# A change to a kernel

A Trainium2 kernel in raw Bass. Each change is traced through the code before it is run; then its result is given, and at the end why.

## The inputs

From the reference program:

~~~python
D_MODEL = 2048
BATCH = 1
SEQ = 256
DEPTH = 2
CHUNK = 64
QBLOCK = 128
N_MIXERS = 2
N_SB_LAYERS = (DEPTH + 1) // 2
N_ML_LAYERS = DEPTH // 2
EPS = 1e-6
SB_HEADS = 16
SB_HEAD_DIM = D_MODEL // SB_HEADS
SB_WIDTH = SB_HEADS * SB_HEAD_DIM
ML_HEADS = 8
ML_QK_DIM = (D_MODEL // 2) // ML_HEADS
ML_V_DIM = D_MODEL // ML_HEADS
ML_QK_WIDTH = ML_HEADS * ML_QK_DIM
ML_V_WIDTH = ML_HEADS * ML_V_DIM
ML_IN_WIDTH = 2 * ML_QK_WIDTH + 2 * ML_V_WIDTH + 2 * ML_HEADS
N_GROUPS = 4
EXPERTS_PER_GROUP = 8
N_EXPERTS = N_GROUPS * EXPERTS_PER_GROUP
TOP_K = 2
EXPERT_FF = D_MODEL // 8
kernel_name = "hybrid_stickbreaking_mlstm_hmoe"
_drawn_inputs = setup_inputs
def setup_inputs(seed: int = 0) -> dict:
    key = jax.random.key(seed)
    ks = jax.random.split(key, 20)
    f32 = jnp.float32
    nrm = lambda k, shape, scale: jax.random.normal(k, shape, f32) * scale
    x = nrm(ks[0], (BATCH, SEQ, D_MODEL), 1.0)
    norm_mix = 1.0 + nrm(ks[1], (DEPTH, D_MODEL), 0.01)
    norm_ffn = 1.0 + nrm(ks[2], (DEPTH, D_MODEL), 0.01)
    norm_final = 1.0 + nrm(ks[3], (D_MODEL,), 0.01)
    sb_w_in = nrm(ks[4], (N_SB_LAYERS, D_MODEL, 3 * SB_WIDTH), D_MODEL ** -0.5)
    sb_w_out = nrm(ks[5], (N_SB_LAYERS, SB_WIDTH, D_MODEL), SB_WIDTH ** -0.5)
    ml_w_in = nrm(ks[6], (N_ML_LAYERS, D_MODEL, ML_IN_WIDTH), D_MODEL ** -0.5)
    ml_b_i = nrm(ks[7], (N_ML_LAYERS, ML_HEADS), 0.1)
    ml_b_f = jnp.linspace(3.0, 6.0, ML_HEADS, dtype=f32)[None, :] + nrm(ks[8], (N_ML_LAYERS, ML_HEADS), 0.1)
    ml_g_head = 1.0 + nrm(ks[9], (N_ML_LAYERS, ML_V_WIDTH), 0.01)
    ml_w_out = nrm(ks[10], (N_ML_LAYERS, ML_V_WIDTH, D_MODEL), ML_V_WIDTH ** -0.5)
    moe_w_group = nrm(ks[11], (DEPTH, D_MODEL, N_GROUPS), D_MODEL ** -0.5)
    moe_b_group = nrm(ks[12], (DEPTH, N_GROUPS), 0.01)
    moe_w_expert = nrm(ks[13], (DEPTH, D_MODEL, N_EXPERTS), D_MODEL ** -0.5)
    moe_b_expert = nrm(ks[14], (DEPTH, N_EXPERTS), 0.01)
    moe_w1 = nrm(ks[15], (DEPTH, N_EXPERTS, D_MODEL, EXPERT_FF), D_MODEL ** -0.5)
    moe_w3 = nrm(ks[16], (DEPTH, N_EXPERTS, D_MODEL, EXPERT_FF), D_MODEL ** -0.5)
    moe_w2 = nrm(ks[17], (DEPTH, N_EXPERTS, EXPERT_FF, D_MODEL), EXPERT_FF ** -0.5)
    return {"x": x, "norm_mix": norm_mix, "norm_ffn": norm_ffn, "norm_final": norm_final,
            "sb_w_in": sb_w_in, "sb_w_out": sb_w_out,
            "ml_w_in": ml_w_in, "ml_b_i": ml_b_i, "ml_b_f": ml_b_f, "ml_g_head": ml_g_head,
            "ml_w_out": ml_w_out,
            "moe_w_group": moe_w_group, "moe_b_group": moe_b_group,
            "moe_w_expert": moe_w_expert, "moe_b_expert": moe_b_expert,
            "moe_w1": moe_w1, "moe_w3": moe_w3, "moe_w2": moe_w2}
def setup_inputs(seed=0):
    import zlib
    import numpy as np
    out = dict(_drawn_inputs(seed))
    spreads = {}
    factors = {'norm_final': 34.599,
     'ml_b_i': 64.0,
     'ml_g_head': 13.208,
     'moe_b_group': 2.768,
     'moe_b_expert': 2.706}
    for name, (base, spread) in spreads.items():
        noise = np.random.default_rng([zlib.crc32(name.encode()), seed]).standard_normal(out[name].shape)
        drawn = base * np.exp(spread * noise) if base else spread * noise
        out[name] = __import__('jax').numpy.asarray(drawn.astype(out[name].dtype))
    for name, factor in factors.items():
        out[name] = (out[name] * factor).astype(out[name].dtype)
    return out
~~~

## The kernel

This version passes the check below. Parts that the changes do not touch are left out, as marked.

~~~python
from contextlib import ExitStack
import numpy as np
import concourse.bass as bass
from concourse import mybir
F32 = mybir.dt.float32
F32R = mybir.dt.float32r
I32 = mybir.dt.int32
ALU = mybir.AluOpType
ACT = mybir.ActivationFunctionType
AX = mybir.AxisListType.X
P = 128
D = 2048
T = 256
TB = T // P
KT = D // P
# ... lines 16 to 18 left out
GROUPS, PER_GROUP = 4, 8
EXPERTS = GROUPS * PER_GROUP
FF = D // 8
ROUTER = GROUPS + EXPERTS
CAP = 32
QUAD = P // CAP
NQUAD = EXPERTS // QUAD
# ... lines 26 to 32 stand in the diff
CLAMP = 40.0
LARGEST = 1e38
SBG = 4
MLG = 2
NGROUP = 4
# ... lines 38 to 41 left out
XC = D // COLS
BANKS = ["T0", "T1", "A0", "A1", "G0", "G1", "S0", "S1"]
# ... lines 44 to 51 stand in the diff
MIDDLE_STARTS = [j for j in range(6 * QUAD) if (j % 4 < 2 if j < 4 * QUAD else j % 2 == 0)]
MIDDLE_LOADS = [MIDDLE_PLACES[j] for j in MIDDLE_STARTS]
NMIDDLE = NQUAD - 3
PLACES_OF = (FIRST_PLACES, SECOND_PLACES, MIDDLE_PLACES, LAST_PLACES)
MIX_SLOTS = 12 * NGROUP + 16
LAST_PARTS = ((0, 512), (512, 512), (1024, 512), (1536, 256), (1792, 256))
PART_OF_UNIT = (0, 0, 1, 1, 2, 2, 3, 4)
LAST_SLOTS = ((16, 17), (18, 19), (20, 21), (22,), (23,))
# ... lines 60 to 74 stand in the diff
PART_STEPS = [(17 + 16 * n, "part", n) for n in range(4)]
PART_BANKS = "GSGS"
SPLIT_READS = 9 + 7 * (NGROUP - 1)
GATE_STEPS = (FIRST_STEPS + [(34, "gates", 0), (54, "columns", 0)] + [(66 + 3 * n, "spread", n) for n in range(8)])
FIRST_X_STEPS = ([(9 + n if n < XC else 17 + n - XC, "squares", n) for n in range(8)]
                 + [(21, "rstd", 0), (38, "row", 0)])
def schedule(steps, slots, ends, scale=1.0, more=(), split_from=2):
    found = [(8 * (j - 2), 0, "split", j) for j in range(split_from, slots)]
    found += [(int(at * scale), 1 + n / 100, name, k) for n, (at, name, k) in enumerate(steps)]
    found += [(at, 0.5, "chunk", c) for c, at in enumerate(ends)]
    found += [(at, 2, name, k) for at, name, k in more]
    return [(at, name, k) for at, _, name, k in sorted(found)]
# ... lines 87 to 93 stand in the diff
                                  schedule(FIRST_X_STEPS, 14, FIRST_X_ENDS, split_from=3))
    SCHEDULES[_layer, "group"] = (schedule(_steps + QUERY_STEPS, 14, GROUP_ENDS) if _layer else
                                  [x for x in schedule(_steps, 14, GROUP_ENDS, more=PART_STEPS)
                                   if x[1:] not in (("chunk", 0), ("chunk", 1))])
    SCHEDULES[_layer, "out"] = schedule(_steps, 16, OUT_ENDS, 0.75, ROUTER_STEPS)
def bank_uses():
# ... lines 100 to 108 left out
    for layer in (0, 1):
# ... lines 110 to 113 left out
        phase(("mix", layer), G=2 * NGROUP if layer else 3 * NGROUP - 1, S=2 * NGROUP if layer else 2 * NGROUP - 1, T=(3 if layer else 2) * NGROUP, A=(1 if layer else 2) * NGROUP)
        phase(("out", layer), G=2, S=2)
        phase(("norm_ffn", layer), A=XC, T0=1)
        phase(("route", layer), G0=1, S0=1)
        phase(("gather", layer), G=2)
        phase(("moe", layer), G=5 * NQUAD - 2, G0=1, A=2 * NQUAD, T=2 * NQUAD, S=4 * NQUAD + 1)
    return first
def build(nc, x_in, norm_mix, norm_ffn, norm_final, sb_w_in, sb_w_out, ml_w_in, ml_b_i, ml_b_f,
# ... lines 122 to 125 left out
    with ctx:
        place = [(nc.sbuf_base + 63) // 64 * 64]
        def at(name, offset, shape, dt=F32):
            return nc.alloc_sbuf_tensor_at(name, shape, dt, offset=offset)
        def sb(name, shape, dt=F32):
# ... lines 131 to 133 left out
            return at(name, offset, shape, dt)
        def sem(name):
            return ctx.enter_context(nc.semaphore(name))
        KB = 1024
# ... lines 138 to 141 left out
        before = sb("before", [P, P])
# ... lines 143 to 154 left out
        rstd = sb("rstd", [P, TB])
# ... lines 156 to 162 left out
        rows_at = place[0]
        h = sb("h", [P, TB, D])
        o_hi = at("o_hi", rows_at, [P, KT, T], F32R)
# ... lines 166 to 168 left out
        xT = at("xT", turned_at, [P, KT, T])
        ring_at = place[0]
        place[0] += (RING - 1) * 8 * KB
        ring = at("ring", ring_at, [P, RING, SLOT])
        last_scale = ring[:, 12, :]
        w_hi = at("w_hi", ring_at + 3 * 8 * KB, [P, HILO, SLOT], F32R)
        w_lo = at("w_lo", ring_at + 6 * 8 * KB, [P, HILO, SLOT], F32R)
        o_lo = at("o_lo", ring_at + 9 * 8 * KB, [P, KT, T], F32R)
        arena_three = at("arena_three", ring_at + 11 * 8 * KB, [P, 4096])
        sp_hi = at("sp_hi", ring_at + 11 * 8 * KB + 4 * 6 * TRI, [P, 2, TRI], F32R)
        sp_lo = at("sp_lo", ring_at + 11 * 8 * KB + 4 * 8 * TRI, [P, 2, TRI], F32R)
# ... lines 180 to 186 stand in the diff
        over_w = xT[:, :, :].rearrange("p k t -> p (k t)")[:, 0:2 * SLOT].rearrange("p (s n) -> p s n", s=2)
        h_rows = h[:, :, :].rearrange("p b n -> p (b n)").rearrange("p (g b k c) -> p g b k c", g=2, b=TB, k=KT // 2)
        class Region:
            def __init__(self, whole):
                self.whole, self.at = whole, 0
            def __call__(self, *shape):
                n = int(np.prod(shape))
                view = self.whole[:, self.at:self.at + n]
                self.at += n
                assert self.at <= self.whole.shape[1], self.at
                names = " ".join("abcd"[:len(shape)])
                sizes = {"abcd"[k]: s for k, s in enumerate(shape) if k}
# ... lines 199 to 205 left out
        neg_at = r.at
        neg_suffix, neg_ones = r(P), r(P)
        neg_suffix_r = at("neg_suffix_r", arena_at + 4 * neg_at, [P, P], F32R)
        neg_ones_r = at("neg_ones_r", arena_at + 4 * (neg_at + P), [P, P], F32R)
# ... lines 210 to 212 left out
        assert r.at <= squares_at
# ... lines 214 to 223 left out
        at_rows = r.at
        gated = r(MLG, TB, ML_DV)
        hs = r(TB, ML_DV)
        r.at = at_rows + 7 * T
        u_col, m_col = r(TB, ML_HEADS), r(TB, ML_HEADS)
        den, ssq, ms, hrs, hnw = r(TB), r(TB), r(TB), r(TB), r(TB)
        assert r.at <= squares_at
        r.at = at_rows
# ... lines 232 to 238 left out
        r(SLOT)
        xe = r(KT, P)
        moe_squares = xe[:, 8:12, :].rearrange("p k n -> p (k n)")
        disp, spread = r(TB, QUAD, CAP), r(TB, P)
        ex, sg, t13 = r(2 * CAP), r(2 * CAP), r(2 * CAP)
        over_d, over_g = r(TB, CAP), r(TB, CAP)
        r.at = SLOT + KT * P + 2 * COLS
        logits = r(TB, ROUTER)
        gsel, gexp, gcmp = r(TB, GROUPS), r(TB, GROUPS), r(TB, GROUPS)
# ... lines 248 to 250 left out
        dm = r(TB, 1)
# ... lines 252 to 254 left out
        psum = {b: ctx.enter_context(nc.psum_tensor(f"psum_{b}", [P, 512], F32)) for b in BANKS}
        filled = {b: sem(f"filled_{b}") for b in BANKS}
        emptied = {b: sem(f"emptied_{b}") for b in BANKS}
        slot_loaded = [sem(f"slot_loaded_{n}") for n in range(PLACES)]
        half_read = sem("half_read")
# ... lines 260 to 262 left out
        split_read = sem("split_read")
# ... lines 264 to 288 left out
        h_ready = sem("h_ready")
        h_late_ready = sem("h_late_ready")
# ... lines 291 to 314 left out
        group_shift = sem("group_shift")
        group_exp = sem("group_exp")
        top2_gap = sem("top2_gap")
        top2_exp = sem("top2_exp")
# ... lines 319 to 365 left out
        def split_was_read(layer, i, j):
            if j < 0:
                i, j = i - 1, j + 12
            if isinstance(i, int) and i == NGROUP:
                c, n = OUT_ORDER[j]
                if n == LAST_BLOCK[c]:
                    return out_filled(layer, c, 1)
                done = sum(1 for d, m in OUT_ORDER[:j + 1] if m != LAST_BLOCK[d])
                return split_read, (SPLIT_READS + 12 + 8 * NGROUP if layer else SPLIT_READS) + done
            c = j // 4
            if layer == 0 and c < 2 and j % 2 and not (isinstance(i, int) and i == 0):
                bank, n = part_use(i, j // 2, 1)
                return filled[bank], n + 1
            if j % 4 == 3:
                return chunk_filled(layer, i, c, 1)
            if layer and j == 1:
                return filled["G1"], query_use(i, 1) + 1
            if layer:
                return split_read, i * 8 + (SPLIT_READS + 12 + 3 * c + j % 4 + 1 - (j > 1))
            if c < 2 and isinstance(i, int) and i == 0:
                return split_read, 3 * c + j % 4 + 1
            if c < 2:
                return split_read, i * 7 + (2 + j // 2 + 1)
            return split_read, i * 7 + (6 + j % 4 + 1)
        def split_hi(act, layer, i, j):
# ... lines 391 to 393 left out
            if not (isinstance(i, int) and i == 0 and j < HILO):
                act.wait_ge(*split_was_read(layer, i, j - HILO))
# ... lines 396 to 400 left out
        def half_slot(tensor, j, half):
            return tensor[:, slot_place(j), half * (SLOT // 2):(half + 1) * (SLOT // 2)]
# ... lines 403 to 415 left out
        def overflow_passes(eng, layer, expert, after=None):
            eng.wait_ge(extra_ready, layer + 1)
            extra = eng.value_load(extra_i[0:1, 0:1], min_val=0, max_val=T // CAP - 1)
            with eng.If(extra > 0):
                with eng.Fori(0, extra) as turn:
                    with eng.Fori(0, EXPERTS) as e:
                        expert(turn * EXPERTS + e, e)
                if after:
                    after()
        def places_of(i):
            if isinstance(i, int) and i in (0, 1, NQUAD - 1):
                return PLACES_OF[min(i, 3)]
            return MIDDLE_PLACES
        def whole_rows(i):
# ... lines 430 to 441 stand in the diff
            n = places_of(i)[j]
            first, second, middle = FIRST_PLACES.count(n), SECOND_PLACES.count(n), MIDDLE_LOADS.count(n)
# ... lines 444 to 449 left out
        def up_bank(i, q):
            return "S1" if isinstance(i, int) and i == 0 and q == 2 else f"A{q % 2}"
        def w13_tile(i, q, k):
            j = 4 * q + 2 * (k // 8)
            one, three = place_index(places_of(i)[j]), place_index(places_of(i)[j + 1])
            c = slice((k % 8) * FF, (k % 8 + 1) * FF)
            return all_places[:, one:three + 1:three - one, c]
# ... lines 457 to 462 left out
        def _(sp_eng):
            def mix_stream(layer, i, slots=range(12)):
                w = (ml_w_in if layer else sb_w_in)[0].rearrange("(k p) n -> p k n", p=P)
                for j in slots:
                    c, k0 = j // CSLOT, 4 * (j % CSLOT)
                    if layer and isinstance(i, int) and i == 0 and j in (1, 2):
                        sp_eng.wait_ge(*up_done(0, NQUAD - 1, QUAD - 1))
                    elif not (isinstance(i, int) and i == 0 and j < RAW):
# ... lines 471 to 475 left out
                    elif layer == 0 and c < 2 and not (isinstance(i, int) and i == 0):
# ... lines 477 to 483 left out
            def out_stream(layer):
                w = (ml_w_out if layer else sb_w_out)[0].rearrange("(k p) n -> p k n", p=P)
                for j, (c, n) in enumerate(OUT_ORDER):
                    sp_eng.wait_ge(lo_made, mix_slot(layer, NGROUP, j) + (1 - RAW))
# ... lines 488 to 491 left out
                    if j in AT_ATTENDED:
                        sp_eng.wait_ge(filled["T1"], first_use["mix", layer]["T1"] + (3 if layer else 2) * NGROUP)
                        moe_load(layer, 0, AT_ATTENDED[j])
# ... lines 495 to 499 left out
            def moe_load(layer, i, j):
                n = places_of(i)[j]
                dst = place_view(n)
                if j < 4 * QUAD and whole_rows(i):
                    w = (moe_w1, moe_w3)[j % 2][layer].rearrange("e (p k) f -> p e (k f)", k=KT)
                    dst = all_places[:, place_index(n):place_index(n) + 2, :].rearrange("p s n -> p (s n)").unsqueeze(1)
                    src = w[:, bass.ds(i * QUAD + j // 4, 1), :]
                elif j < 4 * QUAD:
                    w = (moe_w1, moe_w3)[j % 2][layer].rearrange("e (p k) f -> p e (k f)", k=KT)
                    e, half = j // 4, (j % 4) // 2
                    src = w[:, bass.ds(i * QUAD + e, 1), half * SLOT:(half + 1) * SLOT]
                elif isinstance(i, int) and i == NQUAD - 1:
                    part = [j in slots for slots in LAST_SLOTS].index(True)
                    n0, cols = LAST_PARTS[part]
                    ks = SLOT // cols
# ... lines 515 to 517 left out
                elif whole_rows(i):
                    e = (j - 4 * QUAD) // 2
                    dst = all_places[:, place_index(n):place_index(n) + 2, :].rearrange("p s n -> p (s n)").unsqueeze(1)
# ... lines 521 to 527 left out
            def first_two_quads(layer):
                def load(i, *js):
# ... lines 530 to 545 stand in the diff
                load(1, 3)
# ... lines 547 to 555 stand in the diff
                load(1, 6, 7)
                sp_eng.wait_ge(*up_done(layer, 0, 3))
                load(1, 8, 9, 10, 11)
                sp_eng.wait_ge(*down_done(layer, 0, 0))
                load(1, 12, 13, 14, 16)
                sp_eng.wait_ge(*down_done(layer, 0, 1))
                load(1, 15, 17, 18, 19)
                sp_eng.wait_ge(*up_done(layer, 1, 0))
                load(1, 20, 21, 22, 23)
            def middle_quad(layer, i):
                first = isinstance(i, int)
# ... lines 567 to 578 left out
            def last_quad(layer):
                i = NQUAD - 1
# ... lines 581 to 590 left out
            def overflow(layer):
                o = over[layer]
                def expert(k, e):
                    for half in range(2):
                        sp_eng.wait_ge(o["w_used"], k * 3 + (half + 1))
                        for n, w in enumerate((moe_w1, moe_w3)):
                            src = w[layer].rearrange("e (p k) f -> p e (k f)", k=KT)
                            sp_eng.dma_start(over_w[:, n:n + 1, :], src[:, bass.ds(e, 1), half * SLOT:(half + 1) * SLOT]
# ... lines 599 to 715 left out
        def _(pe):
# ... lines 717 to 719 left out
            def mm(dst, lhsT, rhs, start, stop):
                return pe.matmul(dst, lhsT, rhs, start=start, stop=stop, skip_group_check=True)
# ... lines 722 to 727 left out
            def turn_x(layer, units):
                for u in units:
                    if layer == 0:
                        pe.wait_ge(x_loaded[u // 2], 16)
                    if layer:
                        for b in range(TB):
                            pe.wait_ge(emptied[f"S{b}"], first_use["moe", 0][f"S{b}"] + 4 * (NQUAD - 1) + PART_OF_UNIT[u] + 1)
# ... lines 735 to 924 left out
            def ml_step(g, step, k):
                base = first_use["mix", 1]
                t, a = f"T{k}", f"A{k}"
                if step == "score":
                    if k == 0:
                        pe.wait_ge(query_key_ready, g * MLG + (NGROUP + MLG))
# ... lines 931 to 952 left out
            def mix(layer):
# ... lines 954 to 965 left out
                def during(kind, g):
                    def event(m):
                        for at_, name, k in SCHEDULES[layer, kind]:
                            if at_ == m and name in ("turn", "logits", "turn one", "logits one"):
# ... lines 970 to 974 left out
                with pe.Fori(1, NGROUP) as i:
                    project(layer, i, during("group", i - 1))
                project_out(layer, during("out", NGROUP - 1))
            def project_out(layer, event):
                base = first_use["out", layer]
                for j, (c, n) in enumerate(OUT_ORDER):
                    banks = [f"{'GS'[c % 2]}{b}" for b in range(TB)]
                    if n == FIRST_BLOCK[c]:
                        for b in banks:
                            claim(b, base[b] + c // 2)
                    if j in (0, 6):
                        for t in ("T0", "T1"):
                            per = 3 if layer else 2
                            pe.wait_ge(emptied[t], first_use["mix", layer][t] + per * (NGROUP if j else NGROUP - 1))
                    pe.wait_ge(lo_made, mix_slot(layer, NGROUP, j) + 1)
# ... lines 990 to 992 left out
                    for m, (kk, b) in enumerate(order):
                        k = 4 * n + kk
                        event(8 * j + m)
                        done = n == LAST_BLOCK[c] and kk == 3
                        last = three(psum[banks[b]][:, :], (o_hi, o_lo), b, k,
                                     (slot_place(j), slice(kk * COLS, (kk + 1) * COLS)), n == FIRST_BLOCK[c] and kk == 0, done)
                        if done:
                            last.then_inc(filled[banks[b]], 1)
                    if n != LAST_BLOCK[c]:
# ... lines 1002 to 1011 left out
            def route(layer):
                base = first_use["route", layer]
                keep_busy("T1", 9)
                pe.wait_ge(group_shift, layer + 1)
                keep_busy("T1", 7)
                pe.wait_ge(top2_gap, layer + 1)
# ... lines 1018 to 1023 left out
                g = psum["S0"]
                claim("S0", base["S0"])
# ... lines 1026 to 1038 stand in the diff
                for k in range(8 * half, 8 * half + 8):
                    if ready and k % QUAD == 0:
# ... lines 1041 to 1049 left out
            def quad(layer, i, more):
# ... lines 1051 to 1058 left out
                def turn_gated():
                    pe.wait_ge(disp_gated, i + (layer * NQUAD + 1))
                    for b in range(TB):
                        claim(f"G{b}", i * 5 + base[f"G{b}"])
                        pe.transpose(psum[f"G{b}"][:, 0:P], disp_g[:, b, :], ident[:, :]).then_inc(filled[f"G{b}"], 1)
# ... lines 1064 to 1073 left out
                if isinstance(i, int) and i == 0:
                    first_rows(layer, 0)
                    up(1, 0, lambda k: rows_taken(layer, k)).then_inc(half_read, 1)
                    up(0, 0).then_inc(half_read, 1)
                    up(2, 0).then_inc(half_read, 1)
# ... lines 1079 to 1084 left out
                else:
                    for b in range(2):
                        pe.wait_ge(emptied[f"G{b}"], i * 5 + base[f"G{b}"])
                    rest = range(QUAD)
                for q in rest:
# ... lines 1090 to 1100 left out
                        keep_busy("S0", 4)
                    up(q, 1)
# ... lines 1103 to 1115 stand in the diff
                def down(dc, g, tile, cols):
                    for ft in range(2):
# ... lines 1118 to 1123 left out
                if not more:
                    def down_part(n):
                        g = f"G{n % 2}"
# ... lines 1127 to 1130 left out
                        ks = SLOT // cols
# ... lines 1132 to 1136 left out
                    def scatter_part(n):
                        g = f"G{n % 2}"
# ... lines 1139 to 1169 left out
                for half in range(2):
# ... lines 1171 to 1175 left out
                    for dc in (2 * half, 2 * half + 1):
                        g = f"G{dc % 2}"
                        claim(g, i * 5 + base[g] + 3 + half)
                        down(dc, g, half_row(dc), COLS)
                    for dc in (2 * half, 2 * half + 1):
                        g = f"G{dc % 2}"
# ... lines 1182 to 1186 left out
            def first_rows(layer, half):
                base = first_use["gather", layer]
# ... lines 1189 to 1200 stand in the diff
            def experts(layer):
                quad(layer, 0, True)
                quad(layer, 1, True)
                with pe.Fori(2, NQUAD - 1) as i:
                    quad(layer, i, True)
                overflow(layer)
                quad(layer, NQUAD - 1, False)
            def overflow(layer):
                o = over[layer]
                def expert(k, e):
                    pe.wait_ge(o["slots"], k + 1)
                    for kt in range(KT):
                        for b in range(TB):
                            last = mm(psum["G0"][:, kt * CAP:(kt + 1) * CAP], hv(b, kt), over_d[:, b, :], b == 0, b == 1)
# ... lines 1215 to 1218 left out
                    pe.wait_ge(o["rows"], k + 1)
                    for kt in range(KT):
# ... lines 1221 to 1223 left out
                        last = mm(psum["A0"][CAP * j:CAP * (j + 1), :], over_x[:, kt, :],
# ... lines 1225 to 1264 left out
        def _(act):
# ... lines 1266 to 1285 left out
            def seed_end():
                act.drain()
                act.activation(rstd[:, :], rstd[:, :], ACT.Exp, scale=-0.5).then_inc(rstd_seed, 1)
# ... lines 1289 to 1292 left out
            def scaled_hi(layer, units):
                for u in units:
                    bank, n = turned_bank(layer, u)
                    act.wait_ge(filled[bank], n + 1)
                    for k in (0, 1):
                        last = act.activation(xT_hi[:, 2 * u + k, :], psum[bank][:, k * T:(k + 1) * T], ACT.Copy,
                                              scale=scales[:, layer, 2 * u + k:2 * u + k + 1])
# ... lines 1300 to 1304 left out
            def take_values(layer, i):
# ... lines 1306 to 1309 left out
                act.activation(dst, src, ACT.Copy, scale=rstd[:, 0:1]).then_inc(emptied[bank], 1)
            def turn_copy(layer, c):
                act.wait_ge(filled["A0"], first_use["norm_ffn", layer]["A0"] + c + 1)
                act.copy(xT[:, 4 * c:4 * c + 2, :].rearrange("p k t -> p (k t)"), psum["A0"][:, :]).then_inc(emptied["A0"], 1)
            def sb_group(kind, g, i):
                base = first_use["mix", 0]
                for _, step, k in SCHEDULES[0, kind]:
# ... lines 1317 to 1344 left out
                    if step == "suffix":
                        act.wait_ge(suffix_summed, g * SBG + k + 1)
                        act.activation(prob[:, k % 2, :], psum[a][:, 0:TRI], ACT.Exp).then_inc(emptied[a], 1)
# ... lines 1348 to 1351 left out
            def ml_group(kind, g, i):
                base = first_use["mix", 1]
                for _, step, k in SCHEDULES[1, kind]:
# ... lines 1355 to 1386 left out
                    if step == "num":
# ... lines 1388 to 1390 left out
                        act.activation(hrs, hrs, ACT.Exp, scale=-0.5).then_inc(head_seed, 1)
                    if step == "join":
                        act.wait_ge(filled[t], g * 3 + (base[t] + 3))
                        for n in range(2):
                            at_ = bass.ds((g * MLG + k) * 2 + n, 1)
                            act.activation(o_hi[:, at_, :], psum[t][:, n * T:(n + 1) * T].unsqueeze(1), ACT.Copy,
                                           scale=scales[:, 4, at_]).then_inc(out_hi_made, 1)
# ... lines 1398 to 1404 left out
            def last_chunk(layer):
                c = XC - 1
                for b in range(TB):
# ... lines 1408 to 1412 left out
                    if b == 0:
                        act.wait_ge(filled["A0"], first_use["norm_ffn", layer]["A0"] + c + 1)
                        act.copy(xT[:, 4 * c:4 * c + 4, 0:P], psum["A0"][:, :].rearrange("p (k t) -> p k t", k=4)
                                 ).then_inc(emptied["A0"], 1)
# ... lines 1417 to 1440 left out
            def gates_early():
                act.wait_ge(gate_clip, 1)
                act.activation(g_clip, g_clip, ACT.Exp)
# ... lines 1444 to 1446 left out
                act.activation(g_em, g_em, ACT.Exp)
                act.drain().then_inc(gate_exp, 1)
            def gates_decay(hd):
# ... lines 1450 to 1453 left out
                act.activation(decay[:, hd, 0:T], psum[a][:, 0:T], ACT.Exp, bias=u_col[:, 0, hd:hd + 1])
                act.activation(decay[:, hd, T:TRI], psum[a][:, P:T], ACT.Exp, bias=u_col[:, 1, hd:hd + 1]
                               ).then_inc(emptied[a], 1)
# ... lines 1457 to 1473 stand in the diff
                        t = f"T{q % 2}"
                        act.wait_ge(filled[t], i * 2 + (base[t] + q // 2 + 1))
                        act.wait_ge(exp_taken, i * QUAD + (layer * EXPERTS + q + 1))
                        act.activation(ex, psum[t][:, 0:2 * CAP], ACT.Exp, scale=-1.0).then_inc(silu_exp, 1)
                    for b in range(TB):
                        g = f"G{b}"
                        act.wait_ge(filled[g], i * 5 + (base[g] + 1))
# ... lines 1481 to 1486 stand in the diff
                            act.wait_ge(filled[g], i * 5 + (base[g] + 3 + dc // 2 + 1))
                            act.copy(y[:, dc % 2, :], psum[g][:, :]).then_inc(emptied[g], 1)
                        return
                    def copy_part(n):
                        g, cols = f"G{n % 2}", LAST_PARTS[n][1]
                        act.wait_ge(filled[g], i * 5 + (base[g] + 1 + n // 2 + 1))
                        act.copy(y[:, n % 2, 0:cols], psum[g][:, 0:cols]).then_inc(emptied[g], 1)
                    def squares_part(n, b):
                        act.wait_ge(emptied[f"S{b}"], base[f"S{b}"] + 4 * (NQUAD - 1) + n + 1)
# ... lines 1496 to 1510 left out
                    else:
# ... lines 1512 to 1524 left out
                        squares_end()
# ... lines 1526 to 1532 stand in the diff
            def overflow(layer):
                o = over[layer]
                def expert(k, e):
# ... lines 1536 to 1538 left out
                    act.activation(ex, psum["T0"][:, 0:2 * CAP], ACT.Exp, scale=-1.0).then_inc(o["exp"], 1)
# ... lines 1540 to 1545 left out
            for layer in (0, 1):
# ... lines 1547 to 1549 left out
                with act.Fori(1, NGROUP) as i:
                    group("group", i - 1, i)
                group("out", NGROUP - 1, NGROUP)
                experts(layer)
        @block.vector
        def _(dve):
            def make_rstd(n):
# ... lines 1557 to 1569 left out
                for b in range(TB):
                    dve.scalar_tensor_tensor(out=newton[:, b:b + 1], in0=rstd[:, b:b + 1], scalar=minus_half[:, b:b + 1],
                                             in1=rstd[:, b:b + 1], op0=ALU.mult, op1=ALU.mult)
                dve.drain()
                dve.scalar_tensor_tensor(out=rstd[:, :], in0=newton[:, :], scalar=1.5, in1=rstd[:, :],
                                         op0=ALU.add, op1=ALU.mult)
                dve.drain()
                if n == 2:
                    dve.tensor_scalar(neg_rstd[:, :], rstd[:, :], -1.0, None, ALU.mult)
# ... lines 1579 to 1629 left out
            def take_chunk(layer, i, c):
                if c == value_chunk(layer):
                    bank, full, src, dst = value_parts(layer, i, 1)
                    dve.wait_ge(*full)
                    dve.tensor_scalar(dst, src, rstd[:, 1:2], None, ALU.mult).then_inc(emptied[bank], 1)
# ... lines 1635 to 1848 left out
            def wide(view, shape):
                return view.to_broadcast(shape)
# ... lines 1851 to 1861 stand in the diff
                dve.wait_ge(filled["T0"], first_use["norm_ffn", layer]["T0"] + 1)
                for b in range(TB):
                    last = dve.scalar_tensor_tensor(out=logits[:, b, :], in0=psum["T0"][:, b * ROUTER:(b + 1) * ROUTER],
                                                    scalar=rstd[:, b:b + 1], in1=router_b[:, :],
# ... lines 1866 to 1868 left out
                gl = logits[:, :, 0:GROUPS]
                g4 = [P, TB, GROUPS]
                ge = [P, TB, GROUPS, PER_GROUP]
                el = logits[:, :, GROUPS:ROUTER].rearrange("p b (g e) -> p b g e", g=GROUPS)
                flat4 = logits[:, :, GROUPS:ROUTER]
# ... lines 1874 to 1891 left out
                dve.tensor_tensor(gexp, gl, wide(gmax, g4), ALU.subtract).then_inc(group_shift, 1)
# ... lines 1893 to 1913 left out
                dve.tensor_reduce(dm, dm4, AX, ALU.add).then_inc(top2_gap, 1)
# ... lines 1915 to 1923 left out
                slots_of(0)
                dve.wait_ge(group_exp, layer + 1)
                dve.tensor_reduce(gsum, gexp, AX, ALU.add)
                dve.drain()
                dve.reciprocal(psel, gsum)
                dve.wait_ge(top2_exp, layer + 1)
                w1, w2 = w1c[:, :, 0:1], w2c[:, :, 0:1]
                dve.tensor_scalar(w1, dm, 1.0, None, ALU.add)
# ... lines 1932 to 1936 left out
                dve.tensor_tensor(w2, w1, dm, ALU.mult)
# ... lines 1938 to 1944 left out
            def experts(layer):
                base = first_use["moe", layer]
                def take_rows(c, n):
                    g = f"G{c % 2}"
                    dve.wait_ge(filled[g], n + 1)
                    dve.tensor_tensor(xe[:, 4 * c:4 * c + 4, :], psum[g][:, :].rearrange("p (k n) -> p k n", k=4),
# ... lines 1951 to 1956 stand in the diff
                                          wide(gates[:, b, bass.ds(i * QUAD, QUAD)].unsqueeze(2), [P, QUAD, CAP]), ALU.mult)
                    dve.drain().then_inc(disp_gated, 1)
# ... lines 1959 to 1969 left out
                    def silu(q):
# ... lines 1971 to 1976 left out
                        dve.tensor_tensor(t13, sg, psum[t][:, 0:2 * CAP], ALU.mult)
                        dve.drain()
# ... lines 1979 to 1984 stand in the diff
                        if q == 1 and more:
                            slots_of(i + 1)
                    if more:
                        for c in range(2):
                            take_rows(c, i * 5 + (base[f"G{c}"] + 1))
                    silu(QUAD - 1)
                    if more:
                        for c in range(2, 4):
                            take_rows(c, i * 5 + (base[f"G{c % 2}"] + 2))
# ... lines 1994 to 2004 left out
                    for n, part in enumerate(LAST_PARTS):
# ... lines 2006 to 2019 left out
                                                     ALU.mult, ALU.add, sumsq_c[:, 1, n:n + 1])
                            dve.drain()
# ... lines 2022 to 2033 stand in the diff
                dve.drain()
# ... lines 2035 to 2037 left out
                dve.drain()
# ... lines 2039 to 2046 stand in the diff
            def overflow(layer):
                o = over[layer]
                dve.sem_inc(o["w_used"], 1)
                def expert(k, e):
                    for b in range(TB):
                        at = posm[:, b, bass.ds(e, 1)]
                        dve.tensor_scalar(at, at, -float(CAP), None, ALU.add)
# ... lines 2054 to 2061 left out
                    dve.tensor_tensor(over_x, psum["G0"][:, :].rearrange("p (k s) -> p k s", s=CAP),
                                      wide(expert_scale[:, layer, :].unsqueeze(2), [P, KT, CAP]), ALU.mult
                                      ).then_inc(o["rows"], 1)
                    dve.wait_ge(o["w_used"], k * 3 + 3)
                    by_parity(psum["A0"]).then_inc(o["acc"], 1)
# ... lines 2067 to 2088 left out
            for layer in (0, 1):
# ... lines 2090 to 2096 left out
                with dve.Fori(1, NGROUP) as i:
                    group("group", i - 1, i)
                group("out", NGROUP - 1, NGROUP)
# ... lines 2100 to 2105 left out
            for b, c in OUT_PIECES:
                dve.scalar_tensor_tensor(out=h[:, b, c], in0=x[:, b, c], scalar=rstd[:, b:b + 1], in1=last_scale[:, c],
# ... lines 2108 to 2124 left out
~~~

## The check

Each version is built for the chip and then run in the instruction-level simulator with its race detector on. The run must end, and the outputs must be finite and agree with the reference within bounds. A version can fail by a data race, a semaphore race, a deadlock, NaN or inf, wrong values, a read of memory that it has not written, or a refusal by the build. The simulator fills memory that was never written with NaN and refuses most reads of bytes that still belong to an earlier tile.

## Change 1, to the kernel above

~~~diff
--- before.py
+++ after.py
@@ -26,7 +26,7 @@
 HILO = 3
 SLOT = 2048
 EARLY = {2: 17, 3: 20, 4: 4}
-AT_ATTENDED = {10: 21, 11: 1, 12: 2, 13: 3, 14: 5}
+AT_ATTENDED = {10: 21, 11: 1, 12: 9, 13: 22, 14: 5}
 COLS = 512
 CSLOT = 4
 TRI = 384
@@ -44,8 +44,8 @@
 ARENA = 5920
 RAW = 3
 RING = 17
-PLACES = 22
-FIRST_PLACES = [21, 20, 11, 12, 15, 16, 4, 7, 0, 1, 5, 8, 3, 6, 9, 10, 2, 13, 17, 18, 14, 19, 11, 12]
+PLACES = 23
+FIRST_PLACES = [21, 20, 22, 1, 15, 16, 4, 7, 0, 12, 5, 8, 3, 6, 9, 10, 2, 13, 17, 18, 14, 19, 11, 12]
 SECOND_PLACES = [20, 4, 7, 15, 0, 1, 5, 8, 3, 6, 9, 10, 17, 18, 13, 14, 2, 19, 11, 12, 15, 20, 4, 7]
 LAST_PLACES = 2 * [0, 1, 5, 8, 6, 9, 7, 10, 3, 15, 20, 4]
 MIDDLE_PLACES = [0, 8, 1, 9, 17, 10, 18, 11, 2, 12, 3, 13, 4, 6, 5, 7, 14, 15, 19, 20, 12, 13, 2, 3]
@@ -60,15 +60,16 @@
 OUT_PIECES = [(0, slice(0, D // 4)), (0, slice(D // 4, D // 2)), (0, slice(D // 2, D)),
               (1, slice(0, D // 2)), (1, slice(D // 2, D))]
 OUT_ORDER = [(0, 0), (0, 1), (0, 2), (1, 0), (1, 1), (1, 2), (0, 3), (1, 3),
-             (2, 0), (2, 1), (2, 2), (2, 3), (3, 2), (3, 3), (3, 0), (3, 1)]
-FIRST_BLOCK, LAST_BLOCK = (0, 0, 0, 2), (3, 3, 3, 1)
+             (2, 2), (2, 3), (3, 2), (3, 3), (2, 0), (2, 1), (3, 0), (3, 1)]
+FIRST_BLOCK, LAST_BLOCK = (0, 0, 2, 2), (3, 3, 1, 1)
+LATE_BLOCKS_READ = 11
 SB_STEPS = [(2, "score", 0), (6, "score", 1), (14, "suffix", 0), (18, "suffix", 1),
             (20, "score", 2), (26, "out", 0), (28, "score", 3), (30, "out", 1),
             (38, "suffix", 2), (42, "suffix", 3), (50, "out", 2), (54, "out", 3),
             (7, "parts", 0), (10, "parts", 1), (25, "parts", 2), (33, "parts", 3)]
 FIRST_STEPS = [(1 + n, "squares", n) for n in range(8)] + [(13, "rstd", 0), (27, "row", 0)]
-ROUTER_STEPS = [(66, "turn", 0), (74, "turn", 1), (82, "logits", 0), (90, "logits", 1), (104, "turn", 2),
-                (114, "logits", 2), (126, "turn one", 0), (129, "logits one", 0), (130, "turn one", 1), (131, "logits one", 1)]
+ROUTER_STEPS = [(66, "turn", 0), (74, "turn", 1), (82, "logits", 0), (90, "logits", 1), (117, "turn", 2),
+                (123, "logits", 2), (126, "turn one", 0), (129, "logits one", 0), (130, "turn one", 1), (131, "logits one", 1)]
 ML_STEPS = [(0, "score", 0), (4, "sigmoid", 0), (8, "score", 1), (12, "num", 0), (20, "gate", 0),
             (27, "num", 1), (29, "sigmoid", 1), (11, "open", 0), (33, "open", 1), (36, "gate", 1), (39, "join", 0), (54, "join", 1)]
 QUERY_STEPS = [(17, "query", 0)]
@@ -87,7 +88,7 @@
 TURN_BANKS = (("T0", "T1", "A0", "A1", "S0", "S1", "T0", "T1"), ("T0", "T1", "A0", "A1", "T0", "T1", "S0", "S1"))
 GROUP_ENDS = (32, 64, 96)
 FIRST_X_ENDS = (40, 64, 96)
-OUT_ENDS = (56, 64, 96, 128)
+OUT_ENDS = (56, 64, 112, 128)
 SCHEDULES = {}
 for _layer, _steps in ((0, SB_STEPS), (1, ML_STEPS)):
     SCHEDULES[_layer, "first"] = (schedule(GATE_STEPS + QUERY_STEPS, 14, GROUP_ENDS) if _layer else
@@ -180,7 +181,7 @@
         arena_at = place[0]
         arena = sb("arena", [P, ARENA])
         arena_two = arena[:, 0:SLOT]
-        all_places = at("all_places", rows_at + 8 * KB, [P, PLACES, SLOT])
+        all_places = at("all_places", rows_at, [P, PLACES, SLOT])
         over_y = ring[0:CAP, 13, :]
         over_x = ring[:, 14, 0:KT * CAP].rearrange("p (k s) -> p k s", s=CAP)
         assert place[0] <= nc.sbuf_usable_end, place[0]
@@ -430,12 +431,14 @@
             return not (isinstance(i, int) and i in (0, 1, NQUAD - 1))
         def hv(b, k):
             return h_rows[:, k // 8, b, k % 8, :]
+        def xv(b, k):
+            return x[:, b, :].rearrange("p (c k) -> p k c", k=KT)[:, k, :]
         def h_part(b, c):
             return h_rows[:, c // 2, b, 4 * (c % 2):4 * (c % 2) + 4, :]
         def x_part(b, c):
             return x[:, b, :].rearrange("p (c k) -> p k c", k=KT)[:, 4 * c:4 * c + 4, :]
         def place_index(n):
-            return n + PLACES - RING if n < RING else (n - RING + 1) % (PLACES - RING)
+            return n + PLACES - RING if n < RING else (n - RING + 2) % (PLACES - RING)
         def place_view(n):
             return all_places[:, place_index(n):place_index(n) + 1, :]
         def loads_of(layer, i, j):
@@ -530,16 +533,17 @@
                     for j in js:
                         moe_load(layer, i, j)
                 last = len(OUT_ORDER) - RAW
-                for m, j in enumerate((8, 9, 16)):
+                for m, j in enumerate((8, 3, 16)):
                     sp_eng.wait_ge(lo_made, mix_slot(layer, NGROUP, last + m) + 1)
                     load(0, j)
+                    if m == 0:
+                        sp_eng.wait_ge(*split_was_read(layer, NGROUP, LATE_BLOCKS_READ))
+                        load(0, 0, 15)
                 for m, j in enumerate((12, 6, 10)):
                     sp_eng.wait_ge(*split_was_read(layer, NGROUP, last + m))
                     load(0, j, j + 1)
-                    if m == 0:
-                        load(0, 0, 15)
                 sp_eng.wait_ge(*out_filled(layer, 3, 1))
-                load(0, 14)
+                load(0, 14, 2)
                 sp_eng.wait_ge(filled["T0"], first_use["norm_ffn", layer]["T0"] + 1)
                 load(0, 18, 19)
                 sp_eng.wait_ge(half_read, 3 * layer + 1)
@@ -547,9 +551,10 @@
                 sp_eng.wait_ge(half_read, 3 * layer + 2)
                 load(1, 0)
                 sp_eng.wait_ge(half_read, 3 * layer + 3)
-                load(1, 4, 5)
+                load(1, 4)
+                load(0, 23)
                 sp_eng.wait_ge(*up_done(layer, 0, 0))
-                load(0, 22, 23)
+                load(1, 5)
                 sp_eng.wait_ge(*up_done(layer, 0, 1))
                 load(1, 1, 2)
                 sp_eng.wait_ge(*up_done(layer, 0, 2))
@@ -1026,13 +1031,13 @@
                 mm(g[:, 0:EXPERTS], ones[:, :], mask[:, 0, :], True, False)
                 mm(g[:, 0:EXPERTS], ones[:, :], mask[:, 1, :], False, True).then_inc(filled["S0"], 1)
                 keep_busy("T1", 2)
-            def gather(c, n):
+            def gather(c, n, rows):
                 bank = f"G{c % 2}"
                 claim(bank, n)
                 for k in range(4):
                     for b in range(TB):
                         rhs = disp[:, b, :, :].rearrange("p e s -> p (e s)")
-                        last = mm(psum[bank][:, k * P:(k + 1) * P], hv(b, 4 * c + k), rhs, b == 0, b == 1)
+                        last = mm(psum[bank][:, k * P:(k + 1) * P], rows(b, 4 * c + k), rhs, b == 0, b == 1)
                 last.then_inc(filled[bank], 1)
             def up_half(i, q, half, ready=None):
                 bank = up_bank(i, q)
@@ -1103,13 +1108,17 @@
                     if q == 0:
                         turn_gated()
                 if more:
+                    rows = xv if isinstance(i, int) and i == 0 else hv
+                    if isinstance(i, int) and i == 1:
+                        pe.wait_ge(h_ready, 4 * layer + 4)
+                        pe.wait_ge(h_late_ready, 4 * layer + 4)
                     pe.wait_ge(disp_ready, i + (layer * NQUAD + 2))
                     for c in range(2):
-                        gather(c, i * 5 + base[f"G{c}"] + 1)
+                        gather(c, i * 5 + base[f"G{c}"] + 1, rows)
                 turned(QUAD - 1)
                 if more:
                     for c in range(2, 4):
-                        gather(c, i * 5 + base[f"G{c % 2}"] + 2)
+                        gather(c, i * 5 + base[f"G{c % 2}"] + 2, rows)
                 if not more:
                     keep_busy("A0", 4)
                 pe.wait_ge(hid_ready, i * QUAD + (layer * EXPERTS + QUAD))
@@ -1189,12 +1198,7 @@
                 if half == 0:
                     pe.wait_ge(disp_ready, layer * NQUAD + 1)
                 for c in (2 * half, 2 * half + 1):
-                    if half == 0:
-                        pe.wait_ge(h_ready, 6 * layer + (c + 1) * TB)
-                    else:
-                        pe.wait_ge(h_ready, 6 * layer + c + 3)
-                        pe.wait_ge(h_late_ready, 2 * layer + c - 1)
-                    gather(c, base[f"G{c % 2}"] + half)
+                    gather(c, base[f"G{c % 2}"] + half, xv)
             def rows_taken(layer, k):
                 g = f"G{k // 4 % 2}"
                 pe.wait_ge(emptied[g], first_use["gather", layer][g] + k // 8 + 1)
@@ -1457,17 +1461,15 @@
                 act.drain().then_inc(decay_exp, 1)
             def experts(layer):
                 act.wait_ge(rstd_ready, 2 * layer + 2)
-                for c in range(4):
-                    if c == 2:
-                        act.wait_ge(half_read, 3 * layer + 2)
-                    for b in range(TB if c < 2 else 1):
-                        act.activation(h_part(b, c), x_part(b, c), ACT.Copy, scale=rstd[:, b:b + 1]).then_inc(h_ready, 1)
-                    if c == 0:
-                        act.wait_ge(group_shift, layer + 1)
-                        act.activation(gexp, gexp, ACT.Exp).then_inc(group_exp, 1)
-                    if c == 1:
-                        act.wait_ge(top2_gap, layer + 1)
-                        act.activation(dm, dm, ACT.Exp).then_inc(top2_exp, 1)
+                act.wait_ge(group_shift, layer + 1)
+                act.activation(gexp, gexp, ACT.Exp).then_inc(group_exp, 1)
+                act.wait_ge(top2_gap, layer + 1)
+                act.activation(dm, dm, ACT.Exp).then_inc(top2_exp, 1)
+                def h_rows_of(c):
+                    act.activation(h_part(0, c), x_part(0, c), ACT.Copy, scale=rstd[:, 0:1]).then_inc(h_ready, 1)
+                act.wait_ge(half_read, 3 * layer + 2)
+                h_rows_of(2)
+                h_rows_of(3)
                 def quad(i, more):
                     base = first_use["moe", layer]
                     def silu(q):
@@ -1481,6 +1483,9 @@
                         act.copy(spread[:, b, :], psum[g][:, 0:P]).then_inc(emptied[g], 1)
                     for q in range(QUAD):
                         silu(q)
+                        if isinstance(i, int) and i == 0 and q < 2:
+                            act.wait_ge(filled["A0"], base["A0"] + 1)
+                            h_rows_of(q)
                     if more:
                         for dc in range(4):
                             g = f"G{dc % 2}"
@@ -1526,7 +1531,8 @@
                         seed_of_last(4, 0, 4)
                         seed_of_last(4, 1, 4)
                         seed_end()
-                with act.Fori(0, NQUAD - 1) as i:
+                quad(0, True)
+                with act.Fori(1, NQUAD - 1) as i:
                     quad(i, True)
                 overflow(layer)
                 quad(NQUAD - 1, False)
@@ -1851,11 +1857,17 @@
             def by_parity(bank):
                 return dve.tensor_copy(acc.rearrange("s (w k p) -> s w k p", w=2, k=2),
                                        bank[:, :].rearrange("s (w p k) -> s w k p", w=2, k=2))
-            def slots_of(i):
+            def slots_made(i):
                 full = [P, QUAD, CAP]
                 for b in range(TB):
                     dve.tensor_tensor(disp[:, b], wide(iota[:, :].unsqueeze(1), full),
                                       wide(posm[:, b, bass.ds(i * QUAD, QUAD)].unsqueeze(2), full), ALU.is_equal)
+                dve.drain()
+            def slots_of(i):
+                slots_made(i)
+                if isinstance(i, int) and i < 2:
+                    for b in range(TB):
+                        dve.tensor_scalar(disp[:, b], disp[:, b], rstd[:, b:b + 1], None, ALU.mult)
                 dve.drain().then_inc(disp_ready, 1)
             def route(layer):
                 base = first_use["route", layer]
@@ -1951,6 +1963,8 @@
                                       wide(expert_scale[:, layer, 4 * c:4 * c + 4].unsqueeze(2), [P, 4, P]), ALU.mult
                                       ).then_inc(emptied[g], 1)
                 def quad(i, more):
+                    if isinstance(i, int) and i < 2:
+                        slots_made(i)
                     for b in range(TB):
                         dve.tensor_tensor(disp_g[:, b, :].rearrange("p (e s) -> p e s", e=QUAD),
                                           disp[:, b],
@@ -1979,6 +1993,9 @@
                         dve.tensor_tensor(hid[:, q, :], t13, psum[t][:, 2 * CAP:4 * CAP], ALU.mult).then_inc(emptied[t], 1)
                         dve.drain().then_inc(hid_ready, 1)
                     take(0)
+                    if isinstance(i, int) and i == 0:
+                        late_rows(0)
+                        late_rows(1)
                     for q in range(1, QUAD):
                         take(q)
                         silu(q - 1)
@@ -2022,12 +2039,9 @@
                         if layer == 1 and n == 4:
                             early_mean(2, n)
                     dve.drain()
+                def late_rows(c):
+                    dve.tensor_scalar(h_part(1, c), x_part(1, c), rstd[:, 1:2], None, ALU.mult).then_inc(h_late_ready, 1)
                 for c in range(4):
-                    if c == 2:
-                        dve.wait_ge(half_read, 3 * layer + 2)
-                        for late in (2, 3):
-                            dve.tensor_scalar(h_part(1, late), x_part(1, late), rstd[:, 1:2], None, ALU.mult
-                                              ).then_inc(h_late_ready, 1)
                     take_rows(c, first_use["gather", layer][f"G{c % 2}"] + c // 2)
                 dve.wait_ge(filled["S0"], first_use["route", layer]["S0"] + 1)
                 dve.tensor_reduce(count_max[:, :], psum["S0"][0:1, 0:EXPERTS], AX, ALU.max).then_inc(emptied["S0"], 1)
@@ -2039,8 +2053,11 @@
                 dve.tensor_copy(extra_i[:, :], extra_f[:, :])
                 dve.drain().then_inc(extra_ready, 1)
                 dve.wait_ge(half_read, 3 * layer + 2)
+                late_rows(2)
+                late_rows(3)
                 quad(0, True)
-                with dve.Fori(1, NQUAD - 1) as i:
+                quad(1, True)
+                with dve.Fori(2, NQUAD - 1) as i:
                     quad(i, True)
                 overflow(layer)
                 quad(NQUAD - 1, False)
~~~

### Trace

1. Hunks in order.
- Constants: `AT_ATTENDED` early loads are re-chosen. `PLACES` goes 22 to 23, and `FIRST_PLACES` gains place 22.
- `OUT_ORDER`, `FIRST_BLOCK`, `LAST_BLOCK`, `LATE_BLOCKS_READ = 11`, router steps and `OUT_ENDS` reorder the output projection.
- `all_places` starts 8 KiB lower, at `rows_at`. `place_index` uses `+ 2` modulo 6.
- `xv` is added.
- The SP stream `first_two_quads` moves loads 0, 2, 3, 15, 22, 23 of quad 0 and loads 4, 5 of quad 1.
- PE: `gather` takes `rows`. Quads 0 and 1 gather from raw `x`, and the `h` waits move to quad 1.
- ACT: `h` rows for b = 0 are written after `half_read` 2 (chunks 2, 3) or after `A0` fills (chunks 0, 1). Quad 0 is peeled.
- DVE: `slots_made`, rstd scaling of `disp` for quads 0 and 1, `late_rows`, and quad 1 peeled.

2. Address map. `h = sb("h", [P, TB, D])` is 2·2048·4 = 16 KiB, and `o_hi = at("o_hi", rows_at, [P, KT, T], F32R)` is 16·256·4 = 16 KiB on the same bytes. `o_hi` k 0..7 take bytes 0..8 KiB from `rows_at`, and k 8..15 take 8..16 KiB. `h_rows` is viewed "(g b k c)" with g outermost, so chunks 0, 1 are bytes 0..8 KiB and chunks 2, 3 are 8..16 KiB.

3. Places before: base `rows_at + 8 KB`, with place 21 → (21−17+1)%5 = 0. That is bytes 8..16 KiB: `o_hi` k 8..15, `h` chunks 2, 3. Place 17 → index 1, at 16 KiB. Ring place 0 → index 5, at 48 KiB.

4. Places after: base `rows_at`. Place 17 → 2 (16 KiB), 18 → 3, 19 → 4, 20 → 5 (40 KiB), ring 0 → 6 (48 KiB). All of these keep their bytes. Place 21 → (21−17+2)%6 = 6%6 = 0, bytes 0..8 KiB. Place 22 → 7%6 = 1, bytes 8..16 KiB. Place 21 has therefore moved from the upper half of `h` to the lower half.

5. Are the paired slices in `w13_tile` still legal? It needs `three > one`. Quad 0 gives (21,20) → 0,5; (22,1) → 1,7; (15,16) → 21,22; (4,7) → 10,13; (0,12) → 6,18; (5,8) → 11,14; (3,6) → 9,12; (9,10) → 15,16. Slice 1:8:6 yields 1 and 7, as needed. `SECOND_PLACES` begins 5,10 and 13,21. Every pair is increasing.

6. Output projection, which block is read when. `k = 4 * n + kk`, so blocks 0, 1 read `o_hi` k 0..7 and blocks 2, 3 read k 8..15. The new order is (0,0),(0,1),(0,2),(1,0),(1,1),(1,2),(0,3),(1,3),(2,2),(2,3),(3,2),(3,3),(2,0),(2,1),(3,0),(3,1). After position 11 every block 2, 3 has been read. Positions 12 to 15 still read blocks 0, 1, that is k 0..7, bytes 0..8 KiB.

7. `FIRST_BLOCK` (0,0,2,2) and `LAST_BLOCK` (3,3,1,1) match that order: chunk 2 opens at (2,2) and ends at (2,1); chunk 3 opens at (3,2) and ends at (3,1).

8. SP side. After `lo_made` for slot 13, SP executes `sp_eng.wait_ge(*split_was_read(layer, NGROUP, LATE_BLOCKS_READ))`, then `load(0, 0, 15)`. Position 11 is (3,3) and 3 ≠ `LAST_BLOCK[3]`, so the wait is `split_read` counted through position 11: `done` covers positions 0 to 11 less (0,3) and (1,3), so 10. It says nothing about positions 12 to 15.

9. Where does load 0 write? `places_of(0)[0]` is `FIRST_PLACES[0] = 21`, and `place_view(21)` is `all_places[:, 0:1, :]`, bytes 0..8 KiB, which is `o_hi` k 0..7. Those are the bytes that positions 12 to 15 feed to `three(psum[banks[b]][:, :], (o_hi, o_lo), b, k, ...)`. Could the preceding `lo_made` wait cover them? It is `mix_slot(layer, NGROUP, 13) + 1`: the low half of weight slot 13 has been made, a fact about ACT or DVE splitting, not about PE reading `o_hi` for positions 14 and 15. Positions 14, 15 wait in PE on `lo_made` of 14, 15, values above the one SP waited for, so PE cannot have been required to pass them. The DMA write and the PE reads are unordered.

10. Does another order intervene through the SP queue? The later waits, `split_was_read(last + m)` and `out_filled(layer, 3, 1)`, come after `load(0, 0, 15)` is issued. The load that does sit behind `out_filled(layer, 3, 1)` is `load(0, 14, 2)`, and load 2 goes to place 22, bytes 8..16 KiB, free since position 11. The two halves carry each other's waits.

11. The same crossing later on. `half_read` 2 is signalled by `up(0, 0)`, which reads loads 0 and 1: places 21 and 20, so index 0 is released. ACT then runs `h_rows_of(2)` and `h_rows_of(3)`, and DVE `late_rows(2)`, `late_rows(3)`, all writing g = 1, bytes 8..16 KiB. Those bytes hold place 22, load 2: w1 of expert 0, second half. It is read by `up(0, 1)`, which PE runs afterwards with no wait shown on those writes. This is a second unordered overwrite of live weights.

12. Remaining loads. Load 23 (place 12) follows `half_read` 3, after `up(2, 0)` has read load 9 there. Quad 1's load 5 (place 1) follows `up_done(layer, 0, 0)`, after load 3 there. Load 22 alone uses place 11 in quad 0. These are closed.

13. `h` counts: ACT raises `h_ready` for chunks 2, 3, 0, 1, four per layer, and DVE raises `h_late_ready` four per layer; both match `4 * layer + 4`. `disp` for quads 0, 1 is multiplied by `rstd[:, b:b + 1]` and remade by `slots_made(i)` before `disp_g`. `xv` is a strided SBUF operand with its partitions in dim 0 and a single free dim, so it is legal on TensorE. DVE remakes `disp` of quad 0 only after `take_rows` has waited for all four gathers to fill.

14. Forecast. The first fault met is the quad-0 weight DMA into place 21 during layer 0's output projection: it lands on `o_hi` k 0..7 while positions 12 to 15 still have to read them. The `h` writes over place 22 come later. Nothing printed orders the DMA with the reads, so the race detector is expected to report a data race; wrong values would follow otherwise.

Verdict before the run: it fails with a data race (chance of passing: 4 in 100).

### Result

The version failed with a data race.

~~~text
RaceCondition: Single-core race (core 0)
WRITE(all_places_85) without proper synchronization with prior op READ(o_hi_74) which is PE instruction #2034, but this WRITE is only synchronized with PE instructions through #2032. The current op is SDMA packets on HWDGE queue of SP (qSPDynamicHW) engines 0,1,2,3,4,5,6,7,8,9,10,11,12,13,14,15 (#79 on engine 0).
Prior Instruction I-2510 :  PE Matmult out=[dt.float32@psum_G0_set:[[512, 128], [1, 512]]] in=[dt.float32r@w_lo_79_set+4096:[[6144, 128], [1, 512]], dt.float32r@o_hi_74_set:[[4096, 128], [1, 128]]] start_tensor_calc=False stop_tensor_calc=False tile_size=(128, 128) tile_position=(0, 0) 
Current Instruction I-269 :  SP DMACopy wait:S[split_read]>=40 out=[dt.float32@all_places_85_set:[[47104, 128], [1, 2048]]] in=[dt.float32@in_moe_w1_set:[[4096, 128], [1, 2048]]] queue=qSPDynamicHW mode=Copy oob_is_err=True cce_op=AluOpType.bypass single_packet=False ant_dge_precooked=True  update:S[slot_loaded_21]+=16
~~~

## Trying a fix

Step 9 found this fault: `WRITE(all_places_85)` is load 0 in place 21, index 0, against `READ(o_hi_74)`; `S[split_read]>=40` covers position 11 only. Exchanging places 21 and 22 in `FIRST_PLACES` gives each half its matching wait, and also cures step 11's overwrite of load 2.

~~~diff
--- before.py
+++ after.py
@@ -46,5 +46,5 @@
 RING = 17
 PLACES = 23
-FIRST_PLACES = [21, 20, 22, 1, 15, 16, 4, 7, 0, 12, 5, 8, 3, 6, 9, 10, 2, 13, 17, 18, 14, 19, 11, 12]
+FIRST_PLACES = [22, 20, 21, 1, 15, 16, 4, 7, 0, 12, 5, 8, 3, 6, 9, 10, 2, 13, 17, 18, 14, 19, 11, 12]
 SECOND_PLACES = [20, 4, 7, 15, 0, 1, 5, 8, 3, 6, 9, 10, 17, 18, 13, 14, 2, 19, 11, 12, 15, 20, 4, 7]
 LAST_PLACES = 2 * [0, 1, 5, 8, 6, 9, 7, 10, 3, 15, 20, 4]
~~~

Load 0 now lands on `o_hi` k 8..15, read through position 11; load 2 lands on k 0..7 behind `out_filled(layer, 3, 1)`. `half_read` 2 then frees chunks 2, 3, and the `A0` fill frees chunks 0, 1. The `w13_tile` pairs become 1,5 and 0,7, still increasing. Counts per place and space stay equal. The remaining risk is a later ordering in left-out lines, such as the wait in `take(0)`, so a pass is likely but not certain. Chance of passing: 80 in 100.

The patched version passed the check.

The run confirms that exchanging places 21 and 22 removes the race, and that step 11's crossing, mended by the same line, raises no fault; the patched version was not run on a chip. The patch cures the fault: each load waits for the last read of its own half. It gives up no part of the change and adds no wait. Another place to mend is `place_index`, which could exchange the two indices instead.

## Why change 1 failed

The deciding rule comes from the code's own wait values: a count of finished blocks orders a write behind PE's reads up to the last block counted and behind none after it, so the wait must cover the last read of the bytes that the load writes. Before the change, load 0 went to the upper half of `o_hi` and followed `split_was_read` of position 13, then (3,3), the last read of k 8..15.

A chip could be harmed too: the Trainium skill's overview calls unsynchronised concurrent access to one memory a real hazard, and weights could land on `o_hi` before positions 12 to 15 read it (not run).

The trace in hindsight. The forecast before the run was right, and by the real cause. Steps 4, 6, 8 and 9 decided it, and they hold. Step 1 errs in its list, without effect on the forecast: load 4 of quad 1 does not move, since it stays behind the `half_read` 3 wait, and load 9 of quad 0, which leaves `first_two_quads` for `AT_ATTENDED`, is missing.

Step 11's second overwrite was not reached by the failing run, and lines between `half_read` and `up(q, 1)` are left out. The patched version lacks it: bytes 8..16 KiB hold load 0, which `up(0, 0)` has read before `half_read` 2. Bytes 0..8 KiB hold load 2, and ACT writes there only after `filled["A0"]`. DVE writes there too, by `late_rows(0)` and `late_rows(1)` after `take(0)`, whose wait stands in left-out lines; for that order the text rests on the passing run.

The pairs of step 5 become (22,20), at 1 and 5, and (21,1), at 0 and 7. Both increase, and the simulator accepted them.

To carry over. When a change remaps buffer places over a still-live tensor, or moves a load to an earlier wait, compute each load's byte range and confirm that the waits before it cover the last read of those bytes.
